# A change to a kernel

A Trainium2 kernel in Tile for eight cores. Each change is traced through the code before it is run; then its result is given, and at the end why.

## The inputs

From the reference program:

~~~python
D_MODEL = 2048
BATCH = 1
SEQ = 128
DEPTH = 2
DEC_BATCH = 1
DEC_SEQ = 256
PAST_LEN = 128
GRID_W = 64
EPS = 1e-6
HEAD_DIM = 128
A_HEADS = D_MODEL // 256
A_KV_HEADS = A_HEADS // 4
A_WIDTH = A_HEADS * HEAD_DIM
KV_WIDTH = A_KV_HEADS * HEAD_DIM
Q_BLOCK = 128
ROPE_THETA = 10000.0
ATTN_SCALE = HEAD_DIM ** -0.5
CHUNK = 128
B_GROUPS = 4
B_WIDTH = D_MODEL // 4
B_GC = B_WIDTH // B_GROUPS
POOL_WINDOWS = (2, 4, 8, 16)
C_GROUPS = 4
C_WIDTH = D_MODEL // 4
C_GC = C_WIDTH // C_GROUPS
N_BRANCH = 3
IN_SPLITS = (A_WIDTH, KV_WIDTH, KV_WIDTH, A_WIDTH, B_WIDTH, B_WIDTH, B_WIDTH, C_WIDTH, C_WIDTH)
IN_COLS = 2 * A_WIDTH + 2 * KV_WIDTH + 3 * B_WIDTH + 2 * C_WIDTH
kernel_name = "hybrid_ctx_prefix_gqa_sgu_pool_step"
_drawn_inputs = setup_float32
def setup_float32(seed: int = 0) -> dict:
    key = jax.random.key(0)
    ks = jax.random.split(key, 32)
    nrm = jax.random.normal
    f32 = jnp.float32
    d = D_MODEL
    return {
        "x_prompt": nrm(ks[0], (BATCH, SEQ, d), f32),
        "x_sample": nrm(ks[1], (DEC_BATCH, DEC_SEQ, d), f32),
        "cache_k": nrm(ks[2], (DEC_BATCH, DEPTH, PAST_LEN, A_KV_HEADS, HEAD_DIM), f32),
        "cache_v": nrm(ks[3], (DEC_BATCH, DEPTH, PAST_LEN, A_KV_HEADS, HEAD_DIM), f32),
        "c": nrm(ks[4], (DEC_BATCH, d), f32),
        "c_ctx": nrm(ks[5], (d,), f32),
        "norm_w": 1.0 + 0.02 * nrm(ks[6], (DEPTH, d), f32),
        "w_ada": 0.5 * d ** -0.5 * nrm(ks[7], (DEPTH, d, 3 * d), f32),
        "b_ada": 0.01 * nrm(ks[8], (DEPTH, 3 * d), f32),
        "w_in": d ** -0.5 * nrm(ks[9], (DEPTH, d, IN_COLS), f32),
        "q_norm_w": 1.0 + 0.02 * nrm(ks[10], (DEPTH, HEAD_DIM), f32),
        "k_norm_w": 1.0 + 0.02 * nrm(ks[11], (DEPTH, HEAD_DIM), f32),
        "sgu_norm_w": 1.0 + 0.02 * nrm(ks[12], (DEPTH, B_WIDTH), f32),
        "w_sgu": CHUNK ** -0.5 * nrm(ks[13], (DEPTH, B_GROUPS, CHUNK, CHUNK), f32),
        "b_sgu": 0.02 * nrm(ks[14], (DEPTH, B_GROUPS, CHUNK), f32),
        "w_pool": C_GC ** -0.5 * nrm(ks[15], (DEPTH, C_GROUPS, C_GC, C_GC), f32),
        "pool_scale": 1.0 + 0.02 * nrm(ks[16], (DEPTH, C_WIDTH), f32),
        "w_br_a": A_WIDTH ** -0.5 * nrm(ks[17], (DEPTH, A_WIDTH, d), f32),
        "w_br_b": B_WIDTH ** -0.5 * nrm(ks[18], (DEPTH, B_WIDTH, d), f32),
        "w_br_c": C_WIDTH ** -0.5 * nrm(ks[19], (DEPTH, C_WIDTH, d), f32),
        "w_merge": d ** -0.5 * nrm(ks[20], (DEPTH, d, N_BRANCH * d), f32),
        "b_merge": 0.01 * nrm(ks[21], (DEPTH, N_BRANCH * d), f32),
        "w_out": d ** -0.5 * nrm(ks[22], (DEPTH, d, d), f32),
        "final_norm_w": 1.0 + 0.02 * nrm(ks[23], (d,), f32),
    }
def setup_float32(seed=0):
    import zlib
    import numpy as np
    out = dict(_drawn_inputs(seed))
    spreads = {}
    factors = {'cache_k': 8.0,
     'cache_v': 7.779,
     'norm_w': 2.845,
     'b_ada': 4.164,
     'q_norm_w': 8.0,
     'k_norm_w': 7.696,
     'sgu_norm_w': 8.0,
     'b_sgu': 8.0,
     'pool_scale': 8.0,
     'b_merge': 8.0,
     'final_norm_w': 8.193}
    for name, (base, spread) in spreads.items():
        noise = np.random.default_rng([zlib.crc32(name.encode()), seed]).standard_normal(out[name].shape)
        drawn = base * np.exp(spread * noise) if base else spread * noise
        out[name] = jnp.asarray(drawn.astype(out[name].dtype))
    for name, factor in factors.items():
        out[name] = (out[name] * factor).astype(out[name].dtype)
    return out
def setup_inputs():
    return {k: jnp.asarray(v).astype(jnp.bfloat16) for k, v in setup_float32(0).items()}
~~~

## The kernel

This version passes the check below. Parts that the changes do not touch are left out, as marked.

~~~python
from contextlib import ExitStack
import ml_dtypes
import numpy as np
import concourse.bass as bass
from concourse import mybir
BF = mybir.dt.bfloat16
F32 = mybir.dt.float32
ALU = mybir.AluOpType
ACT = mybir.ActivationFunctionType
AX = mybir.AxisListType
GROUPS = [list(range(8))]
CORES = ("core_a", "core_b", "hbm")
EPS = 1e-6
SCALE = 128.0 ** -0.5
WINDOWS = (2, 4, 8, 16)
RING = 36
def input_shard_spec():
    return {
        "x_prompt": (None, None, CORES),
        "x_sample": (None, None, CORES),
        "cache_k": (None, None, None, "core_b", None),
        "cache_v": (None, None, None, "core_b", None),
# ... lines 23 to 34 left out
def _pool_matrix(n, w):
    m = np.zeros((n, n), np.float64)
    for t in range(n):
        lo, hi = max(t - w // 2, 0), min(t + w - w // 2, n)
        m[lo:hi, t] = 1.0 / (hi - lo)
        m[t, t] -= 1.0
    return m
# ... lines 42 to 68 left out
class Chain:
    def __init__(self, name, n, seq):
        self.name, self.n, self.seq, self.nt = name, n, seq, n // 128
def kernel(tc, ins, outs):
    with ExitStack() as es:
        _kernel(tc, ins, outs, es)
def _kernel(tc, ins, outs, es):
    nc = tc.nc
    V, A, PE, G, SP = nc.vector, nc.scalar, nc.tensor, nc.gpsimd, nc.sync
    pid = SP.partition_id()
    masks_np, pool_np, rope_np, ident_np = _constants()
    d_masks = nc.inline_tensor(masks_np, name="c_masks")
# ... lines 81 to 84 left out
    PW = es.enter_context(tc.sbuf_pool(name="wts", bufs=1))
    PT = es.enter_context(tc.sbuf_pool(name="work", bufs=2))
    PA = es.enter_context(tc.psum_pool(name="psA", bufs=3))
    PY = es.enter_context(tc.psum_pool(name="psY", bufs=1))
    PM = es.enter_context(tc.psum_pool(name="psM", bufs=2))
    PS = es.enter_context(tc.psum_pool(name="psS", bufs=2))
    S = Chain("S", 256, 0)
    P = Chain("P", 128, 1)
    chains = (S, P)
    def psum(pool, shape, dt, tag):
        return pool.tile(shape, dt, name=f"ps_{tag}", tag=tag)
    for ch in chains:
        n, nt = ch.n, ch.nt
        ch.rx = P1.tile([128, 8, 2, n], BF, name=f"rx{ch.name}")
        ch.rss = [P1.tile([128, 8, nt], F32, name=f"rss{ch.name}{l}") for l in range(3)]
        ch.rkv = P1.tile([128, 8, nt * 130], BF, name=f"rkv{ch.name}")
        ch.rbr = P1.tile([128, 8, 2, n], BF, name=f"rbr{ch.name}")
        ch.rmg = P1.tile([128, 8, 2, n], BF, name=f"rmg{ch.name}")
        ch.x = P1.tile([128, 2, n], F32, name=f"x{ch.name}")
    shared = []
    for ch in chains:
        shared += [ch.rx[:], ch.rkv[:], ch.rbr[:], ch.rmg[:]] + [t[:] for t in ch.rss]
    cc = es.enter_context(tc.collective(replica_groups=GROUPS, shared_outs=shared, sems=24))
    sems = iter(cc.sems)
    es.enter_context(tc.manual_schedule())
    def bcast(recv, send, dims):
        sem = next(sems)
        inc = cc.remote_dma_broadcast_einops(recv, send, remote_sem=sem, repeat=f"R p {dims} -> S p R {dims}")
        cc.wait_inc(sem, inc, acquire=[recv])
    is_bc = pid // 4
    is_c = (pid + 2) // 8
    offX = SP.snap(pid * 256 + is_bc * 2048 + is_c * 512)
    offY = SP.snap(pid * 256 + is_bc * 1024 + is_c * 512 + 1536)
    offW = SP.snap(pid * 128 + is_bc * 1024 + 1024)
    off256 = SP.snap(pid * 256)
    loads = []
    small = []
    def load(src, cols):
        kt = 1024 // cols
        t = PW.tile([128, kt, cols], BF, name="w", tag="w", bufs=RING)
        d = SP.dma_start(out=t[:], in_=src)
        ahead = 4 if len(loads) < 44 else 2
        if len(loads) >= ahead:
            tc.add_manual_dep(d.ins, loads[-ahead].ins.name,
                              mybir.DependencyInfo(mybir.DependencyClass.Sync, mybir.DependencyReason.DATA),
                              reason="leave the DMA queue short for the exchanges")
        loads.append(d)
        if small:
            small.pop(0)()
        return t
    def later(out, src):
        small.append(lambda: SP.dma_start(out=out, in_=src))
    def flush():
        while small:
            small.pop(0)()
    def rows(ap, lo, n):
        return ap[lo:lo + n].rearrange("(k p) c -> p k c", p=128)
    def load_ada(l, i):
        src = ins["w_ada"][l, :, bass.ds(off256 + (2048, 0, 4096)[i], 256)].rearrange("(p k) c -> p k c", k=16)
        return [load(src[:, 4 * q:4 * q + 4, :], 256) for q in range(4)]
    def load_in(l, between=lambda: None):
        w = ins["w_in"][l]
        X, W = [], []
        for q in range(4):
            X.append(load(rows(w[:, bass.ds(offX, 256)], 512 * q, 512), 256))
            if q % 2 == 0:
                W.append(load(rows(w[:, bass.ds(offW, 128)], 512 * q, 1024), 128))
        between()
        Y = [load(rows(w[:, bass.ds(offY, 256)], 512 * q, 512), 256) for q in range(4)]
        return X, W, Y
    def load_merge(l, b):
        w = ins["w_merge"][l][:, bass.ds(off256 + b * 2048, 256)]
        return [load(rows(w, 512 * q, 512), 256) for q in range(4)]
    def load_br(l):
        return ([load(rows(ins["w_br_a"][l], 512 * q, 512), 256) for q in range(2)]
                + [load(rows(ins[nm][l], 0, 512), 256) for nm in ("w_br_b", "w_br_c")])
    def load_out(l):
        return [load(rows(ins["w_out"][l], 512 * q, 512), 256) for q in range(4)]
    class L:
        pass
    ly = [L(), L()]
    vA = P1.tile([16, 128], BF, name="vA")
    vB = P1.tile([32, 128], BF, name="vB")
    V.memset(vA[:], 0.0)
    V.memset(vB[:], 0.0)
    R_NW = 6
    R_BM, R_FN, R_SG, R_PS = 6, 18, 20, 24
    def vec_rows(t, base, nm, l, cols):
        for i in range(3):
            later(t[base + 2 * i:base + 2 * i + 2, :],
                  ins[nm][l, bass.ds(off256 + cols[i], 256)].rearrange("(r q) -> r q", r=2))
    craw = P1.tile([128, 2, 16], BF, name="craw")
    ident = P1.tile([128, 128], BF, name="ident")
    for ch in chains:
        ch.xt = P1.tile([128, ch.nt, 256], BF, name=f"xt{ch.name}")
        A.dma_start(out=ch.xt[:], in_=ins["x_sample" if ch is S else "x_prompt"][0].rearrange("(t p) c -> p t c", p=128))
    A.dma_start(out=craw[:, 0, :], in_=ins["c"].rearrange("o (p k) -> (o p) k", k=16))
    A.dma_start(out=craw[:, 1, :], in_=ins["c_ctx"].rearrange("(p k) -> p k", k=16))
    A.dma_start(out=ident[:], in_=d_ident[:, :])
    vec_rows(vA, 0, "b_ada", 0, (2048, 0, 4096))
    later(vA[R_NW:R_NW + 4, :], ins["norm_w"].rearrange("l (r q) -> (l r) q", r=2))
    ly[0].ada = [load_ada(0, 0), load_ada(0, 1)]
    mk = P1.tile([128, 16], F32, name="mk")
    rope = P1.tile([128, 2, 2, 128], F32, name="rope")
    qkw = P1.tile([128, 2, 2, 128], BF, name="qkw")
    poolm = P1.tile([128, 2, 640], BF, name="poolm")
    M_A, M_B, M_C, ISK, NOTK, NOTB, HA, HB, HC, KV0, KV1, G0, G1 = [mk[:, i:i + 1] for i in range(13)]
    def load_side(l):
        y = ly[l]
        for j, nm in ((0, "q_norm_w"), (1, "k_norm_w")):
            later(qkw[:, l, j, :], ins[nm][l:l + 1, :].partition_broadcast(128))
        if l == 0:
            later(rope[:], d_rope[:, :].rearrange("p (j t d) -> p j t d", j=2, t=2))
        y.ck = P1.tile([128, 128], BF, name=f"ck{l}")
        later(y.ck[:], ins["cache_k"][0, l, :, 0, :])
        y.vs = P1.tile([128, 3, 128], BF, name=f"vs{l}")
        later(y.vs[:, 2, :], ins["cache_v"][0, l, :, 0, :])
        y.ws = P1.tile([128, 2, 128], BF, name=f"ws{l}")
        later(y.ws[:], ins["w_sgu"][l].rearrange("g p q -> p g q"))
        y.wp = P1.tile([128, 2, 128], BF, name=f"wp{l}")
        later(y.wp[:], ins["w_pool"][l].rearrange("g p q -> p g q"))
        y.bs = P1.tile([128, 2, 128], BF, name=f"bs{l}")
        later(y.bs[:], ins["b_sgu"][l:l + 1].rearrange("o g q -> o (g q)").partition_broadcast(128))
        if l == 0:
            later(poolm[:], d_pool[bass.ds(pid, 1), :, :].rearrange("o p (g f) -> p (o g) f", g=2))
    later(mk[:], d_masks[bass.ds(pid, 1), :, :].rearrange("o p f -> p (o f)"))
    load_side(0)
    ly[0].win = load_in(0)
    vec_rows(vB, R_BM, "b_merge", 0, (0, 2048, 4096))
    vec_rows(vB, R_BM + 6, "b_merge", 1, (0, 2048, 4096))
    vec_rows(vB, 0, "b_ada", 1, (2048, 0, 4096))
    later(vB[R_FN:R_FN + 2, :], ins["final_norm_w"].rearrange("(r q) -> r q", r=2))
    later(vB[R_SG:R_SG + 4, :], ins["sgu_norm_w"].rearrange("l (r q) -> (l r) q", r=2))
    later(vB[R_PS:R_PS + 4, :], ins["pool_scale"].rearrange("l (r q) -> (l r) q", r=2))
    load_side(1)
    for l in range(2):
# ... lines 221 to 229 left out
    negh = P1.tile([128, 8], F32, name="negh")
    V.memset(negh[:], -0.5)
    ones = P1.tile([128, 1], BF, name="ones")
    V.memset(ones[:], 1.0)
    def rsqrt(out, in_, scale):
        k = in_.shape[1]
        t = PT.tile([128, k], F32, name="rsq", tag="rsq", bufs=4)
        V.tensor_scalar(out=t[:], in0=in_, scalar1=scale, scalar2=EPS, op0=ALU.mult, op1=ALU.add)
        G.tensor_tensor(out=out, in0=t[:], in1=negh[:, 0:k], op=ALU.pow)
    cvec = P1.tile([128, 16, 2], BF, name="cvec")
    th = PT.tile([128, 2, 16], F32, name="th", tag="th", bufs=1)
    A.activation(th[:], craw[:], ACT.Tanh, scale=0.5)
    cs = PT.tile([128, 2, 16], F32, name="cs", tag="cs", bufs=1)
    V.scalar_tensor_tensor(out=cs[:], in0=th[:], scalar=1.0, in1=craw[:], op0=ALU.add, op1=ALU.mult)
    V.tensor_scalar(out=cvec[:].rearrange("p k s -> p s k"), in0=cs[:], scalar1=0.5, scalar2=None, op0=ALU.mult)
    for ch in chains:
        n, nt = ch.n, ch.nt
        ss = PT.tile([128, nt], F32, name=f"ss{ch.name}", tag=f"ss{ch.name}", bufs=2)
        junk = PT.tile([128, 256], BF, name="junk", tag="junk")
        for t in range(nt):
            A.activation(junk[:], ch.xt[:, t, :], ACT.Square, accum_out=ss[:, t:t + 1])
        bcast(ch.rss[0][:], ss[:], "f")
    for ch in chains:
        n, nt = ch.n, ch.nt
        for ct in range(2):
# ... lines 255 to 258 left out
    identf = P1.tile([128, 128], F32, name="identf")
    V.tensor_copy(identf[:], ident[:])
    vcA = P1.tile([128, 16], F32, name="vcA")
    vcB = P1.tile([128, 32], F32, name="vcB")
    def transpose_vec(dst, src, k):
        ps = psum(PS, [128, k], BF, "s")
        PE.transpose(ps[:], src[:], ident[0:k, 0:k])
        V.tensor_copy(dst[:], ps[:])
    def ada_mm(l, i):
        y = ly[l]
        ps = psum(PS, [128, 2, 2], F32, "s")
        for k in range(16):
            for ct in range(2):
                PE.matmul(ps[:, ct, :], y.ada[i][k // 4][:, k % 4, ct * 128:ct * 128 + 128], cvec[:, k, :],
                          start=(k == 0 and ct == 0), stop=(k == 15), skip_group_check=True)
        b = vcA[:, 2 * i:2 * i + 2] if l == 0 else vcB[:, 2 * i:2 * i + 2]
        return ps, b.unsqueeze(2).to_broadcast([128, 2, 2])
    def modulation(l):
        y = ly[l]
        y.a = P1.tile([128, 2, 2], F32, name=f"moda{l}")
        ps, bias = ada_mm(l, 0)
        V.tensor_tensor(out=y.a[:], in0=ps[:], in1=bias, op=ALU.add)
        V.scalar_tensor_tensor(out=y.a[:], in0=y.a[:], scalar=1.0,
                               in1=vcA[:, R_NW + 2 * l:R_NW + 2 * l + 2].unsqueeze(2).to_broadcast([128, 2, 2]),
                               op0=ALU.add, op1=ALU.mult)
        y.sh = P1.tile([128, 2, 2], F32, name=f"modsh{l}")
        ps, bias = ada_mm(l, 1)
        V.tensor_tensor(out=y.sh[:], in0=ps[:], in1=bias, op=ALU.add)
    def modulation_gate(l):
        y = ly[l]
        y.gate = P1.tile([128, 2, 2], F32, name=f"gate{l}")
        ps, bias = ada_mm(l, 2)
        V.tensor_tensor(out=y.gate[:], in0=ps[:], in1=bias, op=ALU.add)
        V.tensor_scalar(out=y.gate[:], in0=y.gate[:], scalar1=0.5, scalar2=None, op0=ALU.mult)
    mI = {}
    bmh = P1.tile([128, 12], F32, name="bmh")
    def tables_once():
        transpose_vec(vcB, vB, 32)
        gh = P1.tile([128, 2], F32, name="gh")
        V.tensor_scalar(out=gh[:], in0=mk[:, 11:13], scalar1=HB, scalar2=None, op0=ALU.mult)
        G0h, G1h = gh[:, 0:1], gh[:, 1:2]
        for nm, col in (("kv0", KV0), ("kv1", KV1), ("g0", G0h), ("g1", G1h), ("b", M_B)):
            mI[nm] = P1.tile([128, 128], BF, name=f"mI{nm}")
            V.tensor_scalar(out=mI[nm][:], in0=ident[:], scalar1=col, scalar2=None, op0=ALU.mult)
        V.tensor_scalar(out=bmh[:], in0=vcB[:, R_BM:R_BM + 12], scalar1=0.5, scalar2=None, op0=ALU.mult)
    def tables_rope(l):
        y = ly[l]
        y.Cq = P1.tile([128, 2, 128], F32, name=f"Cq{l}")
        y.Sq = P1.tile([128, 2, 128], F32, name=f"Sq{l}")
        y.Ck = P1.tile([128, 2, 128], F32, name=f"Ck{l}")
        y.Sk = P1.tile([128, 2, 128], F32, name=f"Sk{l}")
        y.CkP = P1.tile([128, 128], F32, name=f"CkP{l}")
        qw, kw = qkw[:, l, 0, :], qkw[:, l, 1, :]
        cos, sin = rope[:, 0], rope[:, 1]
        for Ct, St, w in ((y.Ck, y.Sk, kw), (y.Cq, y.Sq, qw)):
            V.tensor_tensor(out=Ct[:], in0=cos, in1=w.unsqueeze(1).to_broadcast([128, 2, 128]), op=ALU.mult)
            wv = w.rearrange("p (a j f) -> p a j f", a=2, j=2)
            for t in range(2):
                sv = sin[:, t].rearrange("p (a j f) -> p a j f", a=2, j=2)
                ov = St[:, t].rearrange("p (a j f) -> p a j f", a=2, j=2)
                for j in range(2):
                    V.tensor_tensor(out=ov[:, :, j, :], in0=sv[:, :, j, :], in1=wv[:, :, 1 - j, :], op=ALU.mult)
        V.tensor_scalar(out=y.Ck[:], in0=y.Ck[:], scalar1=ISK, scalar2=NOTK, op0=ALU.mult, op1=ALU.add)
        V.tensor_scalar(out=y.Sk[:], in0=y.Sk[:], scalar1=ISK, scalar2=None, op0=ALU.mult)
        V.tensor_scalar(out=y.CkP[:], in0=kw, scalar1=ISK, scalar2=NOTK, op0=ALU.mult, op1=ALU.add)
    def tables_mix(l):
        y = ly[l]
        y.kT = {"S": P1.tile([128, 384], BF, name=f"kTS{l}"), "P": P1.tile([128, 128], BF, name=f"kTP{l}")}
        pk = psum(PS, [128, 128], BF, "s")
        PE.transpose(pk[:], y.ck[:], ident[:])
        A.activation(y.kT["S"][:, 256:384], pk[:], ACT.Copy)
        y.M = P1.tile([128, 2, 640], BF, name=f"M{l}")
        V.tensor_copy(y.M[:], poolm[:])
        ps = psum(PS, [128, 2, 128], F32, "s")
        for g in range(2):
            PE.matmul(ps[:, g, :], y.ws[:, g, :], mI["b"][:], start=True, stop=True)
        for lo in (0, 256 + 128, 512):
            V.tensor_tensor(out=y.M[:, :, lo:lo + 128], in0=ps[:], in1=poolm[:, :, lo:lo + 128], op=ALU.add)
        y.W2 = P1.tile([128, 2, 128], BF, name=f"W2{l}")
        V.tensor_scalar(out=y.W2[:], in0=y.wp[:], scalar1=M_C, scalar2=None, op0=ALU.mult)
        V.tensor_tensor(out=y.W2[:], in0=y.W2[:], in1=mI["b"][:].unsqueeze(1).to_broadcast([128, 2, 128]), op=ALU.add)
        y.sc = P1.tile([128, 2], F32, name=f"sc{l}")
        V.tensor_scalar(out=y.sc[:], in0=vcB[:, R_SG + 2 * l:R_SG + 2 * l + 2], scalar1=M_B, scalar2=None, op0=ALU.mult)
        V.scalar_tensor_tensor(out=y.sc[:], in0=vcB[:, R_PS + 2 * l:R_PS + 2 * l + 2], scalar=M_C, in1=y.sc[:],
                               op0=ALU.mult, op1=ALU.add)
        V.tensor_scalar(out=y.bs[:], in0=y.bs[:], scalar1=M_B, scalar2=None, op0=ALU.mult)
    def norm_r(l, ch):
        n, nt = ch.n, ch.nt
        tot = PT.tile([128, nt], F32, name="tot", tag=f"tot{ch.name}")
        V.tensor_reduce(out=tot[:], in_=ch.rss[l][:].rearrange("p r t -> p t r"), axis=AX.X, op=ALU.add)
        r = PT.tile([128, nt], F32, name="rtok", tag=f"rtok{ch.name}")
        rsqrt(r[:], tot[:], 1.0 / 2048)
        ps = psum(PS, [128, n], F32, "s")
        for t in range(nt):
            PE.matmul(ps[:, t * 128:t * 128 + 128], r[:, t:t + 1].to_broadcast([128, 128]), identf[:], start=True, stop=True)
        return ps
    def norm_first(ch, ps):
        ch.xr = PT.tile([128, 2, ch.n], F32, name="xr", tag=f"mm{ch.name}", bufs=2)
        V.tensor_tensor(out=ch.xr[:], in0=ch.x[:], in1=ps[:].unsqueeze(1).to_broadcast([128, 2, ch.n]), op=ALU.mult)
    def apply_first(ch):
        y, q = ly[0], ch.seq
        send = PT.tile([128, 2, ch.n], BF, name=f"xs{ch.name}", tag=f"xs{ch.name}", bufs=1)
        V.tensor_scalar(out=send[:, 0, :], in0=ch.xr[:, 0, :], scalar1=y.a[:, 0, q:q + 1], scalar2=y.sh[:, 0, q:q + 1],
                        op0=ALU.mult, op1=ALU.add)
        A.activation(send[:, 1, :], ch.xr[:, 1, :], ACT.Identity, scale=y.a[:, 1, q:q + 1], bias=y.sh[:, 1, q:q + 1])
        bcast(ch.rx[:], send[:], "i n")
    def norm_h(l, ch):
        n, nt = ch.n, ch.nt
        ps = norm_r(l, ch)
        if l < 2:
            y = ly[l]
            send = PT.tile([128, 2, n], BF, name=f"xs{ch.name}", tag=f"xs{ch.name}", bufs=1)
            for ct in range(2):
                tmp = PT.tile([128, n], F32, name="htmp", tag=f"htmp{ch.name}")
                V.scalar_tensor_tensor(out=tmp[:], in0=ch.x[:, ct, :], scalar=y.a[:, ct, ch.seq:ch.seq + 1], in1=ps[:],
                                       op0=ALU.mult, op1=ALU.mult)
                A.activation(send[:, ct, :], tmp[:], ACT.Identity, bias=y.sh[:, ct, ch.seq:ch.seq + 1])
            bcast(ch.rx[:], send[:], "i n")
            return
        xw = PT.tile([128, 2, n], BF, name=f"xs{ch.name}", tag=f"xs{ch.name}", bufs=1)
        for ct in range(2):
            V.scalar_tensor_tensor(out=xw[:, ct, :], in0=ch.x[:, ct, :], scalar=vcB[:, R_FN + ct:R_FN + ct + 1], in1=ps[:],
                                   op0=ALU.mult, op1=ALU.mult)
        pt = psum(PS, [128, nt, 256], BF, "s")
        for t in range(nt):
            for ct in range(2):
                PE.transpose(pt[:, t, ct * 128:ct * 128 + 128], xw[:, ct, t * 128:t * 128 + 128], ident[:])
        send = PT.tile([128, nt, 256], BF, name=f"xf{ch.name}", tag=f"xf{ch.name}", bufs=1)
        A.activation(send[:], pt[:], ACT.Copy)
        rx = ch.rx[:].rearrange("p r i n -> p r (i n)")
        bcast(rx, send[:].rearrange("p t c -> p (t c)"), "f")
        src = rx.rearrange("p r (t c) -> p r t c", t=nt)
        dst = outs[1] if ch is S else outs[0]
        for t in range(nt):
            SP.dma_start(out=dst[0, t * 128:t * 128 + 128, :].rearrange("p (r c) -> p r c", r=8), in_=src[:, :, t, :])
    def proj_tok(l, ch, k):
        X, W, Y = ly[l].win
        st, sp = k == 0, k == 15
        for t in range(ch.nt):
            ht = ch.rx[:, k // 2, k % 2, t * 128:t * 128 + 128]
            PE.matmul(ch.tok[t][:, 0:256], ht, X[k // 4][:, k % 4, :], start=st, stop=sp, skip_group_check=True)
            PE.matmul(ch.tok[t][:, 256:384], ht, W[k // 8][:, k % 8, :], start=False, stop=sp, skip_group_check=True)
    def proj_y(l, ch, k):
        X, W, Y = ly[l].win
        for ct in range(2):
            PE.matmul(ch.yps[:, ct, :], Y[k // 4][:, k % 4, ct * 128:ct * 128 + 128], ch.rx[:, k // 2, k % 2, :],
                      start=k == 0 and ct == 0, stop=k == 15, skip_group_check=True)
    def proj_start(ch):
        ch.tok = [psum(PA, [128, 384], F32, "a") for _ in range(ch.nt)]
    def post_w(l, ch):
        y, nt = ly[l], ch.nt
        send = PT.tile([128, nt * 130], BF, name="kvs", tag=f"kvs{ch.name}", bufs=1)
        ssv = send[:, nt * 128:].rearrange("p (t j) -> p t j", j=2)
        ch.rq = PT.tile([128, nt, 2], F32, name="rq", tag=f"rq{ch.name}")
        ss = PT.tile([128, nt, 3], F32, name="ss3", tag=f"ss3{ch.name}")
        st = PT.tile([128, nt, 2], F32, name="st3", tag=f"st3{ch.name}")
        for j in (2, 0, 1):
            for t in range(nt):
                junk = PT.tile([128, 128], BF, name="junk2", tag="junk2")
                A.activation(junk[:], ch.tok[t][:, j * 128:j * 128 + 128], ACT.Square, accum_out=ss[:, t, 2:3] if j == 2 else st[:, t, j:j + 1])
        rk = PT.tile([128, nt], F32, name="rk", tag=f"rk{ch.name}")
        rsqrt(rk[:], ss[:, :, 2], 1.0 / 128)
        s2 = PT.tile([128, nt], F32, name="s2", tag=f"s2{ch.name}")
        V.tensor_tensor(out=s2[:], in0=st[:, :, 0], in1=st[:, :, 1], op=ALU.add)
        V.tensor_copy(ssv[:, :, 0], s2[:])
        V.tensor_tensor(out=ssv[:, :, 1], in0=s2[:], in1=ssv[:, :, 0], op=ALU.subtract)
        tmp = []
        if ch is S:
            for t in range(nt):
                ps = ch.tok[t]
                t1 = PT.tile([128, 128], F32, name="t1", tag="t1")
                t2 = PT.tile([128, 128], F32, name="t2", tag="t2")
                V.tensor_tensor(out=t1[:], in0=ps[:, 256:384], in1=y.Ck[:, t], op=ALU.mult)
                sw = ps[:, 256:384].rearrange("p (a j f) -> p a j f", a=2, j=2)
                so = t2[:].rearrange("p (a j f) -> p a j f", a=2, j=2)
                sk = y.Sk[:, t].rearrange("p (a j f) -> p a j f", a=2, j=2)
                for j in range(2):
                    V.tensor_tensor(out=so[:, :, j, :], in0=sw[:, :, 1 - j, :], in1=sk[:, :, j, :], op=ALU.mult)
                V.tensor_tensor(out=t1[:], in0=t1[:], in1=t2[:], op=ALU.add)
                tmp.append(t1)
        rw = PT.tile([128, nt], F32, name="rw", tag=f"rw{ch.name}")
        V.tensor_scalar(out=rw[:], in0=rk[:], scalar1=ISK, scalar2=NOTK, op0=ALU.mult, op1=ALU.add)
        for t in range(nt):
            dst = send[:, t * 128:t * 128 + 128]
            if ch is P:
                V.scalar_tensor_tensor(out=dst, in0=ch.tok[t][:, 256:384], scalar=rw[:, t:t + 1], in1=y.CkP[:], op0=ALU.mult, op1=ALU.mult)
            else:
                V.tensor_scalar(out=dst, in0=tmp[t][:], scalar1=rw[:, t:t + 1], scalar2=None, op0=ALU.mult)
        bcast(ch.rkv[:], send[:], "f")
        rsqrt(ch.rq[:].rearrange("p t j -> p (t j)"), st[:].rearrange("p t j -> p (t j)"), 1.0 / 128)
        ch.rqs = PT.tile([128, nt, 2], F32, name="rqs", tag=f"rqs{ch.name}")
        V.tensor_scalar(out=ch.rqs[:], in0=ch.rq[:], scalar1=SCALE, scalar2=None, op0=ALU.mult)
        ch.z = PT.tile([128, nt, 256], BF, name="z", tag=f"z{ch.name}", bufs=1)
        ch.qT = PT.tile([128, 2, ch.n], BF, name="qT", tag=f"qT{ch.name}", bufs=1)
    def post_q(l, ch, t):
        y, ps = ly[l], ch.tok[t]
        A.activation(ch.z[:, t, :], ps[:, 0:256], ACT.Copy)
        qb = PT.tile([128, 2, 128], BF, name="qb", tag="qb")
        u1 = PT.tile([128, 2, 128], F32, name="u1", tag="u1", bufs=1)
        u2 = PT.tile([128, 2, 128], F32, name="u2", tag="u2", bufs=1)
        for h in range(2):
            r = ch.rqs[:, t, h:h + 1]
            pq = ps[:, h * 128:h * 128 + 128]
            if ch is P:
                V.scalar_tensor_tensor(out=qb[:, h], in0=pq, scalar=r, in1=qkw[:, l, 0, :], op0=ALU.mult, op1=ALU.mult)
                continue
            V.scalar_tensor_tensor(out=u1[:, h], in0=pq, scalar=r, in1=y.Cq[:, t], op0=ALU.mult, op1=ALU.mult)
            sw = pq.rearrange("p (a j f) -> p a j f", a=2, j=2)
            so = u2[:, h].rearrange("p (a j f) -> p a j f", a=2, j=2)
            sq = y.Sq[:, t].rearrange("p (a j f) -> p a j f", a=2, j=2)
            for j in range(2):
                V.scalar_tensor_tensor(out=so[:, :, j, :], in0=sw[:, :, 1 - j, :], scalar=r, in1=sq[:, :, j, :],
                                       op0=ALU.mult, op1=ALU.mult)
        if ch is S:
            V.tensor_tensor(out=qb[:], in0=u1[:], in1=u2[:], op=ALU.add)
        return qb
    def post_qT(ch, t, qb):
        pt = psum(PS, [128, 2, 128], BF, "s")
        for h in range(2):
            PE.transpose(pt[:, h, :], qb[:, h, :], ident[:])
        A.activation(ch.qT[:, :, t * 128:t * 128 + 128], pt[:], ACT.Copy)
    def post_y(ch):
        n = ch.n
        ty = PT.tile([128, 2, n], F32, name="ty", tag=f"ty{ch.name}", bufs=1)
        A.activation(ty[:], ch.yps[:], ACT.Tanh, scale=0.5)
        ch.sy = PT.tile([128, 2, n], BF, name="sy", tag=f"sy{ch.name}", bufs=1)
        V.scalar_tensor_tensor(out=ch.sy[:], in0=ty[:], scalar=1.0, in1=ch.yps[:], op0=ALU.add, op1=ALU.mult)
        ch.ya = PT.tile([128, 2, n], BF, name="ya", tag=f"ya{ch.name}", bufs=1)
        V.tensor_scalar(out=ch.ya[:], in0=ch.sy[:], scalar1=HA, scalar2=None, op0=ALU.mult)
    filler = []
    def fill(n):
        for _ in range(n):
            if filler:
                filler.pop(0)()
    def queue_merge(l, ch, pieces):
        y, n = ly[l], ch.n
        ch.tg = PT.tile([128, 3, 2, n], F32, name="tg", tag=f"tg{ch.name}", bufs=1)
        box, out = {}, []
        def piece(b, ct, q):
            if ct == 0 and q == 0:
                box[b] = psum(PM, [128, 2, n], F32, "m")
            ps = box[b]
            step = 16 // pieces
            for k in range(q * step, q * step + step):
                PE.matmul(ps[:, ct, :], y.wm[b][k // 4][:, k % 4, ct * 128:ct * 128 + 128], ch.rx[:, k // 2, k % 2, :],
                          start=(k == 0), stop=(k == 15))
            if q == pieces - 1 and ct == 1:
                for c in range(2):
                    A.activation(ch.tg[:, b, c, :], ps[:, c, :], ACT.Tanh, scale=0.5,
                                 bias=bmh[:, l * 6 + b * 2 + c:l * 6 + b * 2 + c + 1])
        for b in range(3):
            for ct in range(2):
                for q in range(pieces):
                    out.append(lambda b=b, ct=ct, q=q: piece(b, ct, q))
        return out
    def queue_proj(l, ch, post):
        def piece(i):
            if i == 0:
                proj_start(ch)
            if i == 4:
                post()
                ch.yps = psum(PY, [128, 2, ch.n], F32, "y")
            for k in range(4 * (i % 4), 4 * (i % 4) + 4):
                (proj_tok if i < 4 else proj_y)(l, ch, k)
        return [lambda i=i: piece(i) for i in range(8)]
    def attn_start(l, ch):
        y, n, nt = ly[l], ch.n, ch.nt
        ch.rk = rk = ch.rkv[:, :, 0:nt * 128].rearrange("p r (t d) -> p r t d", t=nt)
        ch.kT = kT = y.kT[ch.name]
        ch.nk = kT.shape[1] // 128
        pk = psum(PS, [128, n], F32, "s")
        for t in range(nt):
            PE.matmul(pk[:, t * 128:t * 128 + 128], rk[:, 0, t, :], mI["kv0"][:], start=True, stop=False)
            PE.matmul(pk[:, t * 128:t * 128 + 128], rk[:, 1, t, :], mI["kv1"][:], start=False, stop=True)
        A.activation(kT[:, 0:n], pk[:], ACT.Copy)
        rs = ch.rkv[:, 4:6, nt * 128:].rearrange("p r (t j) -> p t r j", j=2)
        sv = PT.tile([128, nt], F32, name="sv", tag=f"sv{ch.name}")
        V.tensor_reduce(out=sv[:], in_=rs, axis=AX.XY, op=ALU.add)
        ch.rv = PT.tile([128, nt], F32, name="rv", tag=f"rv{ch.name}")
        rsqrt(ch.rv[:], sv[:], 1.0 / 512)
        ch.pu = pu = psum(PS, [128, 2, n], F32, "s")
        for g in range(2):
            for t in range(nt):
                o = pu[:, g, t * 128:t * 128 + 128]
                PE.matmul(o, rk[:, 4 + g, t, :], mI["g0"][:], start=True, stop=False)
                PE.matmul(o, rk[:, 6 + g, t, :], mI["g1"][:], start=False, stop=True)
        ch.vs = vs = y.vs if ch is S else PT.tile([128, 1, 128], BF, name="vP", tag="vP")
        G.tensor_scalar(out=vs[:, 0:nt, :], in0=rk[:, 2], scalar1=KV0, scalar2=None, op0=ALU.mult)
        vt = PT.tile([128, nt, 128], BF, name="vt", tag=f"vt{ch.name}", bufs=1)
        G.tensor_scalar(out=vt[:], in0=rk[:, 3], scalar1=KV1, scalar2=None, op0=ALU.mult)
        G.tensor_tensor(out=vs[:, 0:nt, :], in0=vs[:, 0:nt, :], in1=vt[:], op=ALU.add)
        ch.pT = PT.tile([128, ch.nk, 2, n], BF, name="pT", tag=f"pT{ch.name}", bufs=1)
        ch.units = [(t, h) for t in range(nt) for h in range(2)]
        ch.prob, ch.stat = {}, {}
    def score(ch, u):
        t, h = u
        T = ch.nk * 128
        sc = psum(PA, [128, T], F32, "a")
        PE.matmul(sc[:], ch.qT[:, h, t * 128:t * 128 + 128], ch.kT[:], start=True, stop=True)
        mx = PT.tile([128, 3], F32, name="mx", tag="mx", bufs=4)
        V.tensor_reduce(out=mx[:, 0:1], in_=sc[:], axis=AX.X, op=ALU.max, negate=True)
        p = PT.tile([128, T], BF, name="p", tag=f"p{ch.name}", bufs=4 if ch is S else 2)
        A.activation(p[:], sc[:], ACT.Exp, bias=mx[:, 0:1], accum_out=mx[:, 2:3])
        ch.prob[u], ch.stat[u] = p, mx
    def scale_p(ch, u):
        p, mx = ch.prob[u], ch.stat[u]
        V.reciprocal(mx[:, 1:2], mx[:, 2:3])
        V.tensor_scalar(out=p[:], in0=p[:], scalar1=mx[:, 1:2], scalar2=None, op0=ALU.mult)
    def turn(ch, u, eng):
        t, h = u
        p = ch.prob[u]
        pt = psum(PS, [128, ch.nk, 128], BF, "s")
        for j in range(ch.nk):
            PE.transpose(pt[:, j, :], p[:, j * 128:j * 128 + 128], ident[:])
        if eng is A:
            A.activation(ch.pT[:, :, h, t * 128:t * 128 + 128], pt[:], ACT.Copy)
        else:
            V.tensor_copy(ch.pT[:, :, h, t * 128:t * 128 + 128], pt[:])
    def mix_start(l, ch):
        y, n, nt = ly[l], ch.n, ch.nt
        V.tensor_scalar(out=ch.rv[:], in0=ch.rv[:], scalar1=M_B, scalar2=NOTB, op0=ALU.mult, op1=ALU.add)
        for t in range(nt):
            V.tensor_scalar(out=ch.z[:, t, :], in0=ch.z[:, t, :], scalar1=ch.rv[:, t:t + 1], scalar2=None, op0=ALU.mult)
        ch.ue = PT.tile([128, 2, n], BF, name="ue", tag=f"ue{ch.name}", bufs=1)
        V.scalar_tensor_tensor(out=ch.ue[:], in0=ch.pu[:], scalar=HC, in1=ch.sy[:], op0=ALU.add, op1=ALU.mult)
    def mix_mid(l, ch):
        y, n, nt = ly[l], ch.n, ch.nt
        pd = psum(PS, [128, 2, n], F32, "s")
        for g in range(2):
            for t in range(nt):
                m = y.M[:, g, t * 256:t * 256 + 256] if ch is S else y.M[:, g, 512:640]
                PE.matmul(pd[:, g, :], ch.z[:, t, g * 128:g * 128 + 128], m, start=(t == 0), stop=(t == nt - 1))
        ch.dT = PT.tile([128, 2, n], BF, name="dT", tag=f"dT{ch.name}", bufs=1)
        A.activation(ch.dT[:], pd[:], ACT.Copy)
    def mix_end(l, ch):
        y, n, nt = ly[l], ch.n, ch.nt
        po = psum(PS, [128, 2, n], F32, "s")
        for g in range(2):
            PE.matmul(po[:, g, :], y.W2[:, g, :], ch.dT[:, g, :], start=True, stop=True)
        ch.bo = bo = PT.tile([128, 2, n], BF, name="bo", tag=f"bo{ch.name}", bufs=1)
        for g in range(2):
            V.scalar_tensor_tensor(out=bo[:, g, :].rearrange("p (t q) -> p t q", t=nt),
                                   in0=po[:, g, :].rearrange("p (t q) -> p t q", t=nt), scalar=y.sc[:, g:g + 1],
                                   in1=y.bs[:, g, :].unsqueeze(1).to_broadcast([128, nt, 128]), op0=ALU.mult, op1=ALU.add)
    def attn_end(l, ch):
        n = ch.n
        V.tensor_tensor(out=ch.bo[:], in0=ch.bo[:], in1=ch.ue[:], op=ALU.mult)
        at = psum(PM, [128, 2, n], F32, "m")
        for j in range(ch.nk):
            PE.matmul(at[:], ch.vs[:, j, :], ch.pT[:, j], start=(j == 0), stop=(j == ch.nk - 1))
        V.tensor_tensor(out=ch.ya[:], in0=at[:], in1=ch.ya[:], op=ALU.mult)
        V.tensor_tensor(out=ch.bo[:], in0=ch.bo[:], in1=ch.ya[:], op=ALU.add)
        bcast(ch.rbr[:], ch.bo[:], "i n")
    def branches(l, ch):
        y, n = ly[l], ch.n
        acc = None
        for b, (lo, hi) in enumerate(((0, 8), (8, 12), (12, 16))):
            ps = psum(PM, [128, 2, n], F32, "m")
            for ct in range(2):
                for k in range(lo, hi):
                    PE.matmul(ps[:, ct, :], y.wbr[k // 4][:, k % 4, ct * 128:ct * 128 + 128], ch.rbr[:, k // 2, k % 2, :],
                              start=(k == lo), stop=(k == hi - 1))
            m = PT.tile([128, 2, n], F32, name="mm", tag=f"mm{ch.name}", bufs=2)
            V.scalar_tensor_tensor(out=m[:], in0=ch.tg[:, b], scalar=1.0, in1=ps[:], op0=ALU.add, op1=ALU.mult)
            if acc is not None:
                dst = m if b == 1 else PT.tile([128, 2, n], BF, name="mgs", tag=f"mgs{ch.name}", bufs=1)
                V.tensor_tensor(out=dst[:], in0=m[:], in1=acc[:], op=ALU.add)
                m = dst
            acc = m
        bcast(ch.rmg[:], acc[:], "i n")
    def out_proj(l, ch):
        y, n, nt = ly[l], ch.n, ch.nt
        ps = psum(PM, [128, 2, n], F32, "m")
        sq = PT.tile([128, 2, n], BF, name="sq", tag=f"sq{ch.name}", bufs=1)
        for ct in range(2):
            for k in range(16):
                PE.matmul(ps[:, ct, :], y.wo[k // 4][:, k % 4, ct * 128:ct * 128 + 128], ch.rmg[:, k // 2, k % 2, :],
                          start=(k == 0), stop=(k == 15))
        for ct in range(2):
            V.scalar_tensor_tensor(out=ch.x[:, ct, :], in0=ps[:, ct, :], scalar=y.gate[:, ct, ch.seq:ch.seq + 1],
                                   in1=ch.x[:, ct, :], op0=ALU.mult, op1=ALU.add)
            A.activation(sq[:, ct], ch.x[:, ct], ACT.Square)
        ch.sq = sq
    def row_sums(l, ch):
        nt = ch.nt
        pss = psum(PS, [128, nt], F32, "s")
        for t in range(nt):
            for ct in range(2):
                PE.matmul(pss[:, t:t + 1], ch.sq[:, ct, t * 128:t * 128 + 128], ones[:], start=(ct == 0), stop=(ct == 1))
        ss = PT.tile([128, nt], F32, name=f"ss{ch.name}", tag=f"ss{ch.name}", bufs=2)
        V.tensor_copy(ss[:], pss[:])
        bcast(ch.rss[l + 1][:], ss[:], "f")
    first = [norm_r(0, ch) for ch in chains]
    for ch, ps in zip(chains, first):
        norm_first(ch, ps)
    transpose_vec(vcA, vA, 16)
    modulation(0)
    for ch in chains:
        apply_first(ch)
    for l in range(2):
        u = [(t, h) for t in range(2) for h in range(2)]
        proj_start(S)
        for k in range(16):
            if l == 0 and k == 12:
                tables_once()
                tables_rope(0)
                tables_mix(0)
            proj_tok(l, S, k)
        post_w(l, S)
        if l == 1:
            out_proj(0, P)
        S.yps = psum(PY, [128, 2, S.n], F32, "y")
        for k in range(16):
            if l == 1 and k == 8:
                row_sums(0, P)
            proj_y(l, S, k)
        ms = queue_merge(l, S, 2)
        filler.extend(ms[:7] + queue_proj(l, P, lambda: post_w(l, P)) + ms[7:])
        qS = [post_q(l, S, t) for t in range(2)]
        if l == 1:
            fill(1)
            norm_h(1, P)
        post_y(S)
        fill(4 - l)
        for t in range(2):
            post_qT(S, t, qS[t])
        fill(1)
        attn_start(l, S)
        fill(1)
        score(S, u[0])
        score(S, u[1])
        mix_start(l, S)
        fill(1)
        score(S, u[2])
        score(S, u[3])
        mix_mid(l, S)
        scale_p(S, u[0])
        scale_p(S, u[1])
        fill(2)
        turn(S, u[0], V)
        turn(S, u[1], A)
        mix_end(l, S)
        scale_p(S, u[2])
        scale_p(S, u[3])
        fill(2)
        turn(S, u[2], V)
        turn(S, u[3], A)
        fill(2)
        attn_end(l, S)
        fill(2)
        qP = post_q(l, P, 0)
        post_y(P)
        if l == 0:
            tables_rope(1)
        fill(99)
        post_qT(P, 0, qP)
        modulation_gate(l)
        attn_start(l, P)
        score(P, u[0])
        score(P, u[1])
        branches(l, S)
        mix_start(l, P)
        scale_p(P, u[0])
        scale_p(P, u[1])
        filler.extend(queue_merge(l, P, 1))
        fill(1)
        mix_mid(l, P)
        turn(P, u[0], V)
        turn(P, u[1], A)
        fill(1)
        mix_end(l, P)
        attn_end(l, P)
        kv = P1.tile([128, 4, 128], BF, name=f"kvout{l}")
        A.activation(kv[:], P.rkv[:, 0:4, 0:128], ACT.Copy)
        for j in range(2):
            SP.dma_start(out=outs[2 + j][0, l, :, :, :], in_=kv[:, 2 * j:2 * j + 2, :])
        if l == 1:
            fill(99)
        fill(1)
        out_proj(l, S)
        fill(1)
        row_sums(l, S)
        if l == 0:
            tables_mix(1)
            fill(99)
            modulation(1)
        norm_h(l + 1, S)
        branches(l, P)
    out_proj(1, P)
    row_sums(1, P)
    norm_h(2, P)
~~~

## The check

Each version is built for the chip and then run in the instruction-level simulator with its race detector on. The run must end, and the outputs must be finite and agree with the reference within bounds. A version can fail by a data race, a semaphore race, a deadlock, NaN or inf, wrong values, a read of memory that it has not written, or a refusal by the build. The simulator fills memory that was never written with NaN and refuses most reads of bytes that still belong to an earlier tile. Tile gives a tile its slot at its first write; tiles of one tag take their slots in the order in which the code first writes them, while other ready work may be reordered; a deadlock over slots is found when the kernel is built.

## Change 1, to the kernel above

~~~diff
--- before.py
+++ after.py
@@ -119,16 +119,21 @@
     off256 = SP.snap(pid * 256)
     loads = []
     small = []
+    hold = {}
+    def wait_for(a, b):
+        tc.add_manual_dep(a.ins, b.ins.name,
+                          mybir.DependencyInfo(mybir.DependencyClass.Sync, mybir.DependencyReason.DATA),
+                          reason="leave the DMA queue short for the exchanges")
     def load(src, cols):
         kt = 1024 // cols
         t = PW.tile([128, kt, cols], BF, name="w", tag="w", bufs=RING)
         d = SP.dma_start(out=t[:], in_=src)
         ahead = 4 if len(loads) < 44 else 2
         if len(loads) >= ahead:
-            tc.add_manual_dep(d.ins, loads[-ahead].ins.name,
-                              mybir.DependencyInfo(mybir.DependencyClass.Sync, mybir.DependencyReason.DATA),
-                              reason="leave the DMA queue short for the exchanges")
+            wait_for(d, loads[-ahead])
         loads.append(d)
+        for i in hold.pop(len(loads), ()):
+            wait_for(d, i)
         if small:
             small.pop(0)()
         return t
@@ -169,10 +174,10 @@
     V.memset(vB[:], 0.0)
     R_NW = 6
     R_BM, R_FN, R_SG, R_PS = 6, 18, 20, 24
-    def vec_rows(t, base, nm, l, cols):
-        for i in range(3):
-            later(t[base + 2 * i:base + 2 * i + 2, :],
-                  ins[nm][l, bass.ds(off256 + cols[i], 256)].rearrange("(r q) -> r q", r=2))
+    def vec_rows(t, base, src, n):
+        for r in range(2):
+            later(t[base + n * r:base + n * r + n, :], src[:, bass.ds(off256 + 128 * r, 128)])
+    PART = (1, 0, 2)
     craw = P1.tile([128, 2, 16], BF, name="craw")
     ident = P1.tile([128, 128], BF, name="ident")
     for ch in chains:
@@ -181,7 +186,7 @@
     A.dma_start(out=craw[:, 0, :], in_=ins["c"].rearrange("o (p k) -> (o p) k", k=16))
     A.dma_start(out=craw[:, 1, :], in_=ins["c_ctx"].rearrange("(p k) -> p k", k=16))
     A.dma_start(out=ident[:], in_=d_ident[:, :])
-    vec_rows(vA, 0, "b_ada", 0, (2048, 0, 4096))
+    vec_rows(vA, 0, ins["b_ada"][0].rearrange("(b c) -> b c", b=3), 3)
     later(vA[R_NW:R_NW + 4, :], ins["norm_w"].rearrange("l (r q) -> (l r) q", r=2))
     ly[0].ada = [load_ada(0, 0), load_ada(0, 1)]
     mk = P1.tile([128, 16], F32, name="mk")
@@ -210,9 +215,8 @@
     later(mk[:], d_masks[bass.ds(pid, 1), :, :].rearrange("o p f -> p (o f)"))
     load_side(0)
     ly[0].win = load_in(0)
-    vec_rows(vB, R_BM, "b_merge", 0, (0, 2048, 4096))
-    vec_rows(vB, R_BM + 6, "b_merge", 1, (0, 2048, 4096))
-    vec_rows(vB, 0, "b_ada", 1, (2048, 0, 4096))
+    vec_rows(vB, R_BM, ins["b_merge"].rearrange("l (b c) -> (l b) c", b=3), 6)
+    vec_rows(vB, 0, ins["b_ada"][1].rearrange("(b c) -> b c", b=3), 3)
     later(vB[R_FN:R_FN + 2, :], ins["final_norm_w"].rearrange("(r q) -> r q", r=2))
     later(vB[R_SG:R_SG + 4, :], ins["sgu_norm_w"].rearrange("l (r q) -> (l r) q", r=2))
     later(vB[R_PS:R_PS + 4, :], ins["pool_scale"].rearrange("l (r q) -> (l r) q", r=2))
@@ -271,7 +275,7 @@
             for ct in range(2):
                 PE.matmul(ps[:, ct, :], y.ada[i][k // 4][:, k % 4, ct * 128:ct * 128 + 128], cvec[:, k, :],
                           start=(k == 0 and ct == 0), stop=(k == 15), skip_group_check=True)
-        b = vcA[:, 2 * i:2 * i + 2] if l == 0 else vcB[:, 2 * i:2 * i + 2]
+        b = (vcA if l == 0 else vcB)[:, 0:6].rearrange("p (r b) -> p r b", r=2)[:, :, PART[i]]
         return ps, b.unsqueeze(2).to_broadcast([128, 2, 2])
     def modulation(l):
         y = ly[l]
@@ -294,13 +298,14 @@
     bmh = P1.tile([128, 12], F32, name="bmh")
     def tables_once():
         transpose_vec(vcB, vB, 32)
+        V.tensor_scalar(out=bmh[:], in0=vcB[:, R_BM:R_BM + 12], scalar1=0.5, scalar2=None, op0=ALU.mult)
+    def tables_masks():
         gh = P1.tile([128, 2], F32, name="gh")
         V.tensor_scalar(out=gh[:], in0=mk[:, 11:13], scalar1=HB, scalar2=None, op0=ALU.mult)
         G0h, G1h = gh[:, 0:1], gh[:, 1:2]
         for nm, col in (("kv0", KV0), ("kv1", KV1), ("g0", G0h), ("g1", G1h), ("b", M_B)):
             mI[nm] = P1.tile([128, 128], BF, name=f"mI{nm}")
             V.tensor_scalar(out=mI[nm][:], in0=ident[:], scalar1=col, scalar2=None, op0=ALU.mult)
-        V.tensor_scalar(out=bmh[:], in0=vcB[:, R_BM:R_BM + 12], scalar1=0.5, scalar2=None, op0=ALU.mult)
     def tables_rope(l):
         y = ly[l]
         y.Cq = P1.tile([128, 2, 128], F32, name=f"Cq{l}")
@@ -342,12 +347,16 @@
         V.scalar_tensor_tensor(out=y.sc[:], in0=vcB[:, R_PS + 2 * l:R_PS + 2 * l + 2], scalar=M_C, in1=y.sc[:],
                                op0=ALU.mult, op1=ALU.add)
         V.tensor_scalar(out=y.bs[:], in0=y.bs[:], scalar1=M_B, scalar2=None, op0=ALU.mult)
-    def norm_r(l, ch):
-        n, nt = ch.n, ch.nt
+    def row_rms(l, ch):
+        nt = ch.nt
         tot = PT.tile([128, nt], F32, name="tot", tag=f"tot{ch.name}")
         V.tensor_reduce(out=tot[:], in_=ch.rss[l][:].rearrange("p r t -> p t r"), axis=AX.X, op=ALU.add)
         r = PT.tile([128, nt], F32, name="rtok", tag=f"rtok{ch.name}")
         rsqrt(r[:], tot[:], 1.0 / 2048)
+        return r
+    def norm_r(l, ch):
+        n, nt = ch.n, ch.nt
+        r = row_rms(l, ch)
         ps = psum(PS, [128, n], F32, "s")
         for t in range(nt):
             PE.matmul(ps[:, t * 128:t * 128 + 128], r[:, t:t + 1].to_broadcast([128, 128]), identf[:], start=True, stop=True)
@@ -358,14 +367,17 @@
     def apply_first(ch):
         y, q = ly[0], ch.seq
         send = PT.tile([128, 2, ch.n], BF, name=f"xs{ch.name}", tag=f"xs{ch.name}", bufs=1)
-        V.tensor_scalar(out=send[:, 0, :], in0=ch.xr[:, 0, :], scalar1=y.a[:, 0, q:q + 1], scalar2=y.sh[:, 0, q:q + 1],
+        d = V.tensor_scalar(out=send[:, 0, :], in0=ch.xr[:, 0, :], scalar1=y.a[:, 0, q:q + 1], scalar2=y.sh[:, 0, q:q + 1],
                         op0=ALU.mult, op1=ALU.add)
         A.activation(send[:, 1, :], ch.xr[:, 1, :], ACT.Identity, scale=y.a[:, 1, q:q + 1], bias=y.sh[:, 1, q:q + 1])
+        if ch is P:
+            wait_for(d, loads[13])
         bcast(ch.rx[:], send[:], "i n")
+        return d
     def norm_h(l, ch):
         n, nt = ch.n, ch.nt
         ps = norm_r(l, ch)
-        if l < 2:
+        if True:
             y = ly[l]
             send = PT.tile([128, 2, n], BF, name=f"xs{ch.name}", tag=f"xs{ch.name}", bufs=1)
             for ct in range(2):
@@ -374,23 +386,35 @@
                                        op0=ALU.mult, op1=ALU.mult)
                 A.activation(send[:, ct, :], tmp[:], ACT.Identity, bias=y.sh[:, ct, ch.seq:ch.seq + 1])
             bcast(ch.rx[:], send[:], "i n")
-            return
+    def final_send(ch):
+        n, nt = ch.n, ch.nt
         xw = PT.tile([128, 2, n], BF, name=f"xs{ch.name}", tag=f"xs{ch.name}", bufs=1)
         for ct in range(2):
-            V.scalar_tensor_tensor(out=xw[:, ct, :], in0=ch.x[:, ct, :], scalar=vcB[:, R_FN + ct:R_FN + ct + 1], in1=ps[:],
-                                   op0=ALU.mult, op1=ALU.mult)
+            V.tensor_scalar(out=xw[:, ct, :], in0=ch.x[:, ct, :], scalar1=vcB[:, R_FN + ct:R_FN + ct + 1], scalar2=None,
+                            op0=ALU.mult)
         pt = psum(PS, [128, nt, 256], BF, "s")
         for t in range(nt):
             for ct in range(2):
                 PE.transpose(pt[:, t, ct * 128:ct * 128 + 128], xw[:, ct, t * 128:t * 128 + 128], ident[:])
         send = PT.tile([128, nt, 256], BF, name=f"xf{ch.name}", tag=f"xf{ch.name}", bufs=1)
         A.activation(send[:], pt[:], ACT.Copy)
-        rx = ch.rx[:].rearrange("p r i n -> p r (i n)")
-        bcast(rx, send[:].rearrange("p t c -> p (t c)"), "f")
-        src = rx.rearrange("p r (t c) -> p r t c", t=nt)
+        ch.rf = ch.rx[:].rearrange("p r i n -> p r (i n)")
+        bcast(ch.rf, send[:].rearrange("p t c -> p (t c)"), "f")
+    def final_store(ch):
+        n, nt = ch.n, ch.nt
+        r = row_rms(2, ch)
+        src = ch.rf.rearrange("p r (t c) -> p r t c", t=nt)
         dst = outs[1] if ch is S else outs[0]
         for t in range(nt):
-            SP.dma_start(out=dst[0, t * 128:t * 128 + 128, :].rearrange("p (r c) -> p r c", r=8), in_=src[:, :, t, :])
+            for half in range(2):
+                o = PW.tile([128, 4, 256], BF, name="w", tag="w", bufs=RING)
+                i = src[:, 4 * half:4 * half + 4, t, :]
+                if half == 0:
+                    V.tensor_scalar(out=o[:], in0=i, scalar1=r[:, t:t + 1], scalar2=None, op0=ALU.mult)
+                else:
+                    A.activation(o[:], i, ACT.Copy, scale=r[:, t:t + 1])
+                SP.dma_start(out=dst[0, t * 128:t * 128 + 128, half * 1024:half * 1024 + 1024].rearrange("p (r c) -> p r c", r=4),
+                             in_=o[:])
     def proj_tok(l, ch, k):
         X, W, Y = ly[l].win
         st, sp = k == 0, k == 15
@@ -505,7 +529,7 @@
             if q == pieces - 1 and ct == 1:
                 for c in range(2):
                     A.activation(ch.tg[:, b, c, :], ps[:, c, :], ACT.Tanh, scale=0.5,
-                                 bias=bmh[:, l * 6 + b * 2 + c:l * 6 + b * 2 + c + 1])
+                                 bias=bmh[:, 6 * c + 3 * l + b:6 * c + 3 * l + b + 1])
         for b in range(3):
             for ct in range(2):
                 for q in range(pieces):
@@ -653,16 +677,16 @@
         norm_first(ch, ps)
     transpose_vec(vcA, vA, 16)
     modulation(0)
-    for ch in chains:
-        apply_first(ch)
+    dS = apply_first(S)
+    wait_for(loads[11], dS)
+    apply_first(P)
     for l in range(2):
         u = [(t, h) for t in range(2) for h in range(2)]
         proj_start(S)
         for k in range(16):
-            if l == 0 and k == 12:
-                tables_once()
+            if l == 0 and k == 14:
+                tables_masks()
                 tables_rope(0)
-                tables_mix(0)
             proj_tok(l, S, k)
         post_w(l, S)
         if l == 1:
@@ -674,14 +698,17 @@
             proj_y(l, S, k)
         ms = queue_merge(l, S, 2)
         filler.extend(ms[:7] + queue_proj(l, P, lambda: post_w(l, P)) + ms[7:])
+        if l == 0:
+            tables_once()
         qS = [post_q(l, S, t) for t in range(2)]
-        if l == 1:
-            fill(1)
-            norm_h(1, P)
         post_y(S)
-        fill(4 - l)
+        fill(4)
         for t in range(2):
             post_qT(S, t, qS[t])
+        if l == 1:
+            norm_h(1, P)
+        else:
+            tables_mix(0)
         fill(1)
         attn_start(l, S)
         fill(1)
@@ -734,16 +761,22 @@
             SP.dma_start(out=outs[2 + j][0, l, :, :, :], in_=kv[:, 2 * j:2 * j + 2, :])
         if l == 1:
             fill(99)
+            branches(1, P)
+            out_proj(1, S)
+            row_sums(1, S)
+            final_send(S)
+            out_proj(1, P)
+            row_sums(1, P)
+            final_send(P)
+            final_store(S)
+            final_store(P)
+            break
         fill(1)
-        out_proj(l, S)
+        out_proj(0, S)
         fill(1)
-        row_sums(l, S)
-        if l == 0:
-            tables_mix(1)
-            fill(99)
-            modulation(1)
-        norm_h(l + 1, S)
-        branches(l, P)
-    out_proj(1, P)
-    row_sums(1, P)
-    norm_h(2, P)
+        row_sums(0, S)
+        tables_mix(1)
+        fill(99)
+        modulation(1)
+        norm_h(1, S)
+        branches(0, P)
~~~

### Trace

1. The diff, hunk by hunk.
   - `hold`, `wait_for`: `load` keeps its old edge through `wait_for`. `hold` stays empty.
   - `vec_rows`: two DMAs per source, n rows each, into `vA`/`vB`. `PART` is added.
   - Callers: `b_ada[0]` into `vA`, `b_merge` and `b_ada[1]` into `vB`.
   - `ada_mm`: bias columns picked with stride 3.
   - `tables_once` is split; `tables_masks` takes `gh` and `mI`.
   - `row_rms` is cut out of `norm_r`.
   - `apply_first`: returns its VectorE instruction; for P that instruction waits for `loads[13]`.
   - `norm_h` loses its final part. `final_send` broadcasts unnormalised x into `rx`. `final_store` scales into tag "w" tiles and stores.
   - The `bmh` index in `queue_merge` changes.
   - Main: `wait_for(loads[11], dS)`; the tables and `norm_h(1, P)` move; layer 1 has a new tail ending in `break`.

2. `hold.pop(len(loads), ())` always returns `()`, so it adds no edge. `wait_for(d, loads[-ahead])` passes the same arguments as the removed call.

3. Vector rows. `b_ada[0]` is 6144 long and becomes [3, 2048]. For r=0, rows 0..2 get columns pid·256..+127; for r=1, rows 3..5 get the next 128. At pid=7 the last column is 1792+128+127 = 2047, in bounds. A `vcA` column is therefore 3r+b. Scale was offset 2048 (b=1), shift 0 (b=0), gate 4096 (b=2), which is `PART=(1, 0, 2)`. `[:, 0:6]` viewed as "p (r b)" and indexed by `PART[i]` gives columns b and 3+b, shape [128,2], matching ct. This is correct.

4. `b_merge` as "(l b) c" is [6, 2048]. Its rows land at 6+6r+3l+b, from 6 to 17, just below `R_FN=18`. `bmh` copies columns 6..17, so its index is 6r+3l+b, and the reader uses `6 * c + 3 * l + b`. For l=1, b=2, c=1 that is 11, the last column. `vB` rows 0..5 hold `b_ada[1]`, and `norm_w` keeps rows 6..9 of `vA`. No collision.

5. Do the small loads still come out? `vA` now queues 3 closures, popped by loads 0..2. `mk` and the nine of `load_side(0)` go with loads 8..17; the seven for `vB` follow from load 18 on. All lie before the 36-slot ring wraps, provided the left-out lines 221 to 229 keep calling `load`.

6. Can the new load edges close a cycle? Numbering: ada 0..7; X 8, W 9, X 10, X 11, W 12, X 13, Y 14..17. `loads[11]` waits for `dS`. `dS` needs `S.xr` (the rss exchange, `xt` and `ident`, loaded from the ScalarE queue), `vcA` (closures 0..2) and `y.a`, `y.sh` (loads 0..7, `cvec`). None sits at or after load 11. P's instruction waits for `loads[13]`, which is behind `loads[11]`, hence behind `dS`; `dS` does not wait for P. The chain is dS → 11 → 13 → P.

7. Could the rss broadcast sit behind load 11 on the sync queue? It is written after all the loads. The loaders imply 42 tiles a layer against 36 slots, so later loads need slots released by matmuls that themselves need exchanges. A broadcast held behind every load would have stopped the passing version already. The same fact shows a load can wait for an instruction written later. The forward edge is therefore of a kind already in use.

8. The moved tables. `tables_masks` and `tables_rope(0)` run at k=14 and read `mk`, `ident`, `rope`, `qkw`; they are VectorE only, so the open `tok` groups are undisturbed. `post_w` reads `y.Ck` and `y.CkP` afterwards. `tables_once` precedes the first `fill`, so `bmh` exists before the fourth piece reads it. `tables_mix(0)` follows `post_qT` and precedes `attn_start`, the first reader of `y.kT`; it finds `mI["b"]`, `vcB` and `y.bs` made. Each new "s" tile is evacuated by its own function, so two slots suffice.

9. `norm_h(1, P)` now follows `fill(4)` and `post_qT`. The layer 1 filler starts with seven S pieces: four in `fill(4)`, then one at each of three `fill(1)`. The first P projection comes in the next `fill(2)`, after the broadcast. `row_sums(0, P)` was written at k=8 of `proj_y`. The order holds.

10. `final_send` drops the wait on `rss[2]` from all cores. Can core i overwrite `rx` on core j while j still reads it? Core i's `x` comes from `out_proj(1, ch)`, which reads `rmg` from every core. Core j sends `rmg` after `branches`, which reads all of `tg` (every merge read of `rx`) and `rbr`. `rbr` holds j's own `bo`, made from `z`, `qT`, `ue`, `ya`, that is, from every `proj_tok` and `proj_y`. So j's reads finish before its `rmg` send, which finishes before i's final send. This holds for S and P; in the tail `branches(1, P)` precedes `out_proj(1, P)`. Closed by data dependences.

11. Semaphores: 2 initial, 2 first rx, 2·2·4 for kv, br, mg and rss, 2 for `norm_h(1)`, 2 final: 24, equal to `sems=24`.

12. `final_store`. `r` is [128, nt] with tokens on partitions, and so is the transposed `send`; thus `r[:, t:t + 1]` is the right per-row factor. `i` is [128,4,256]; half 1 takes ranks 4..7 to columns 1024..2047. The output tile is 4·256 bf16, 2048 bytes, the size of a weight tile. Six such tiles come after every load in the code, and their slots come from weights whose matmuls are earlier. The ScalarE half uses Copy with a per-partition `scale`; the Trainium skill's page "ScalarE: Activation LUTs" allows scale as a [128,1] pointer operand. VectorE's scalar is fp32 [P,1], legal.

13. Values: the row factor commutes with the column weight and the transpose. The only difference is one additional bf16 rounding of x·w, about 2^-9 relative, comparable with the output's own rounding.

14. Tail: `fill(99)` empties the P merges before `branches(1, P)`. `PM` tiles are read before the second next is needed. `break` skips only layer 0's lines, and the kv stores precede it. `tot` and `rtok` have two buffers each; S and P use separate tags.

15. Weighing: no fault was found. The riskiest new access is the early write into remote `rx`, closed by `out_proj(1, ch)` reading `rmg` from every core. The forward edge on `loads[11]` is next, closed because `dS` uses only loads 0..7. The remaining doubts are the builder's handling of that edge and of Copy with a pointer scale. The forecast is a pass.

Verdict before the run: it passes the check (chance of passing: 83 in 100).

### Result

The version passed the check.

## Why change 1 passed

A near version read memory that it had not written, or went out of bounds:

~~~text
concourse.bass_interp.WorkerFailure: Worker process crashed during simulation: 1 (exit code 1), 2 (exit code 1), 3 (exit code 1), 4 (exit code 1), 6 (exit code 1)
Worker 1 raised ValueError: vA_138: access pattern [[256, 3], [1, 256]] at element offset 0, with 2-byte elements, spans bytes [0, 512) of each partition, counted from the tensor's first byte there, but the tensor's bytes there are [0, 256). On trn2 a run past the end does not wrap into the next partition: it lands on whatever is allocated after the tensor in the same one. Keep the access inside the tensor, or allocate one tensor that covers the whole range
[cut]
~~~

From that version to this one:

~~~diff
--- before.py
+++ after.py
@@ -176,6 +176,6 @@
     R_BM, R_FN, R_SG, R_PS = 6, 18, 20, 24
     def vec_rows(t, base, src, n):
-        later(t[base:base + 2 * n, :].rearrange("(b r) q -> b r q", r=2),
-              src[:, bass.ds(off256, 256)].rearrange("b (r q) -> b r q", r=2))
+        for r in range(2):
+            later(t[base + n * r:base + n * r + n, :], src[:, bass.ds(off256 + 128 * r, 128)])
     PART = (1, 0, 2)
     craw = P1.tile([128, 2, 16], BF, name="craw")
@@ -276,5 +276,5 @@
                 PE.matmul(ps[:, ct, :], y.ada[i][k // 4][:, k % 4, ct * 128:ct * 128 + 128], cvec[:, k, :],
                           start=(k == 0 and ct == 0), stop=(k == 15), skip_group_check=True)
-        b = (vcA if l == 0 else vcB)[:, 2 * PART[i]:2 * PART[i] + 2]
+        b = (vcA if l == 0 else vcB)[:, 0:6].rearrange("p (r b) -> p r b", r=2)[:, :, PART[i]]
         return ps, b.unsqueeze(2).to_broadcast([128, 2, 2])
     def modulation(l):
@@ -530,5 +530,5 @@
                 for c in range(2):
                     A.activation(ch.tg[:, b, c, :], ps[:, c, :], ACT.Tanh, scale=0.5,
-                                 bias=bmh[:, l * 6 + b * 2 + c:l * 6 + b * 2 + c + 1])
+                                 bias=bmh[:, 6 * c + 3 * l + b:6 * c + 3 * l + b + 1])
         for b in range(3):
             for ct in range(2):
@@ -703,5 +703,5 @@
         qS = [post_q(l, S, t) for t in range(2)]
         post_y(S)
-        fill(4 - l)
+        fill(4)
         for t in range(2):
             post_qT(S, t, qS[t])
~~~

The easiest place to break was the layout of the packed vectors. In the near version, the destination `t[base:base + 2 * n, :].rearrange("(b r) q -> b r q", r=2)` puts alternate rows into a later dim. With n=3 on `vA`, dim 0 steps 256 elements, two rows of 128. Dims r and q merge into one run of 256 elements, 512 bytes, but a row of `vA` holds 128 bf16, 256 bytes. The message prints this: `[[256, 3], [1, 256]]`, bytes [0, 512) against [0, 256).

The deciding rule is stated by the message and by the Trainium skill's DMA page: the partition comes from dim 0, and a longer run stays in the same partition.

Here `t[base + n * r:base + n * r + n, :]` names n consecutive rows of 128 elements, one DMA for each r, so no later dim crosses a row. That changes the row order to 3r+b for `b_ada` and 6r+3l+b for `b_merge`. The readers follow: `[:, :, PART[i]]` takes columns b and 3+b, and `bmh[:, 6 * c + 3 * l + b:6 * c + 3 * l + b + 1]` ends at 11 of 12. Keeping the old indices would have paired biases with wrong columns (not run).

On a chip. No chip run of this version is shown, and a pass in the simulator leaves that open.

The trace in hindsight. The forecast was right. Steps 3 and 4 decided it for the lines where the near version failed: they place every row and match every reader, and their figures 2047, 17 and 11 recount. They do not mention the dim 0 rule; plain row slices meet it. Step 5 rested on the left-out loader lines, as it says. Step 7 rested on them too, and on a guess about the broadcasts' queue. Step 12's "come after every load in the code" holds whatever the left-out lines contain: all of them stand above the main loop, and no printed line below line 229 calls `load`. Recounts agree: 42 tiles a layer, 24 semaphores, six output tiles of 2048 bytes. The pass settles, for the build and simulator, the forward edge on `loads[11]` and Copy with a pointer scale.

To carry over. When small DMAs into an SBUF tile are merged, check that the destination's dim 0 alone walks partitions and that the remaining dims fit one row. If the row order changes to allow this, recompute every reader's column index.
